# A change to a kernel

A Trainium2 kernel in raw Bass. Each change is traced through the code before it is run; then its result is given, and at the end why.

## The inputs

From the reference program:

~~~python
D_MODEL = 1024
BATCH = 1
SEQ = 512
DEPTH = 2
N_A_LAYERS = DEPTH // 2
N_B_LAYERS = DEPTH - N_A_LAYERS
EPS = 1e-5
N_MOD = 9
D_FF = 2816
FFN_HALF = 0.5
SSM_EXPAND = 2
D_INNER = SSM_EXPAND * D_MODEL
SSM_HEADDIM = 64
SSM_HEADS = D_INNER // SSM_HEADDIM
SSM_GROUPS = 8
SSM_STATE = 128
CONV_WIDTH = 4
CHUNK = 128
CONV_DIM = D_INNER + 2 * SSM_GROUPS * SSM_STATE
IN_PROJ_DIM = D_INNER + CONV_DIM + SSM_HEADS
ATT_HEADS = 16
KV_HEADS = 4
HEAD_DIM = 64
WINDOW = 128
kernel_name = "yoco_mamba2_swa_sink_macaron_adaln"
_drawn_inputs = setup_inputs
def setup_inputs(seed: int = 0) -> dict:
    key = jax.random.key(seed)
    ks = jax.random.split(key, 32)
    f32 = jnp.float32
    nrm = lambda k, shape, s: jax.random.normal(k, shape, f32) * s
    D = D_MODEL
    dt0 = jnp.exp(jax.random.uniform(ks[10], (N_A_LAYERS, SSM_HEADS), f32,
                                     np.log(1e-3), np.log(1e-1)))
    dt_bias = dt0 + jnp.log(-jnp.expm1(-dt0))
    return {
        "x": nrm(ks[0], (BATCH, SEQ, D), 1.0),
        "c": nrm(ks[1], (BATCH, D), 1.0),
        "ffn_norm_w": 1.0 + nrm(ks[2], (DEPTH, 2, D), 0.02),
        "ffn_w_gu": nrm(ks[3], (DEPTH, 2, D, 2 * D_FF), D ** -0.5),
        "ffn_w_down": nrm(ks[4], (DEPTH, 2, D_FF, D), D_FF ** -0.5),
        "mod_w": nrm(ks[5], (DEPTH, D, N_MOD * D), 0.5 * D ** -0.5),
        "mod_b": nrm(ks[6], (DEPTH, N_MOD * D), 0.02),
        "mix_norm_w": 1.0 + nrm(ks[7], (DEPTH, D), 0.02),
        "ssm_w_in": nrm(ks[8], (N_A_LAYERS, D, IN_PROJ_DIM), D ** -0.5),
        "ssm_conv_w": nrm(ks[9], (N_A_LAYERS, CONV_WIDTH, CONV_DIM), CONV_WIDTH ** -0.5),
        "ssm_conv_b": nrm(ks[11], (N_A_LAYERS, CONV_DIM), 0.02),
        "ssm_dt_bias": dt_bias,
        "ssm_a_log": jnp.log(jax.random.uniform(ks[12], (N_A_LAYERS, SSM_HEADS), f32, 1.0, 16.0)),
        "ssm_d": 1.0 + nrm(ks[13], (N_A_LAYERS, SSM_HEADS), 0.1),
        "ssm_norm_w": 1.0 + nrm(ks[14], (N_A_LAYERS, D_INNER), 0.02),
        "ssm_w_out": nrm(ks[15], (N_A_LAYERS, D_INNER, D), D_INNER ** -0.5),
        "kv_norm_w": 1.0 + nrm(ks[16], (D,), 0.02),
        "kv_mod_w": nrm(ks[17], (D, 2 * D), 0.5 * D ** -0.5),
        "kv_mod_b": nrm(ks[18], (2 * D,), 0.02),
        "w_kv": nrm(ks[19], (D, 2 * KV_HEADS * HEAD_DIM), D ** -0.5),
        "b_kv": nrm(ks[20], (2 * KV_HEADS * HEAD_DIM,), 0.02),
        "attn_w_q": nrm(ks[21], (N_B_LAYERS, D, ATT_HEADS * HEAD_DIM), D ** -0.5),
        "attn_b_q": nrm(ks[22], (N_B_LAYERS, ATT_HEADS * HEAD_DIM), 0.02),
        "attn_sinks": nrm(ks[23], (N_B_LAYERS, ATT_HEADS), 0.5),
        "attn_w_o": nrm(ks[24], (N_B_LAYERS, ATT_HEADS * HEAD_DIM, D), (ATT_HEADS * HEAD_DIM) ** -0.5),
        "attn_b_o": nrm(ks[25], (N_B_LAYERS, D), 0.02),
        "final_norm_w": 1.0 + nrm(ks[26], (D,), 0.02),
    }
def setup_inputs(seed=0):
    import zlib
    import numpy as np
    out = dict(_drawn_inputs(seed))
    spreads = {}
    factors = {'ffn_norm_w': 8.0,
     'mix_norm_w': 6.58,
     'ssm_conv_b': 21.217,
     'ssm_d': 200.0,
     'ssm_norm_w': 26.613,
     'kv_norm_w': 21.356,
     'kv_mod_b': 8.0,
     'b_kv': 64.0,
     'attn_b_q': 8.0,
     'attn_sinks': 200.0,
     'attn_b_o': 64.0,
     'final_norm_w': 23.397}
    for name, (base, spread) in spreads.items():
        noise = np.random.default_rng([zlib.crc32(name.encode()), seed]).standard_normal(out[name].shape)
        drawn = base * np.exp(spread * noise) if base else spread * noise
        out[name] = __import__('jax').numpy.asarray(drawn.astype(out[name].dtype))
    for name, factor in factors.items():
        out[name] = (out[name] * factor).astype(out[name].dtype)
    return out
~~~

## The kernel

This version passes the check below. Parts that the changes do not touch are left out, as marked.

~~~python
from contextlib import ExitStack
import concourse.bass as bass
from concourse import mybir
F32 = mybir.dt.float32
F32R = mybir.dt.float32r
ALU = mybir.AluOpType
ACT = mybir.ActivationFunctionType
AX = mybir.AxisListType
P = 128
D = 1024
T = 512
DT = D // P
# ... lines 13 to 21 left out
ONE = 1
SLAB = 8 * P
# ... lines 24 to 42 left out
 M_SH1B, M_SC1B, M_G1B, M_SHMB, M_SCMB, M_GMB, M_SH2B, M_SC2B, M_G2B) = range(20)
NMOD = 20
# ... lines 45 to 61 left out
def trunk(nc, w_stream, w_mod, w_first, w_dt, x_in, c_in, c_32_in, cols_in, ssm_cols_in, ssm_rows_in, att_rows_in, out):
    ctx = ExitStack()
    with ctx:
        def sem(name):
            return ctx.enter_context(nc.semaphore(name))
        def sb(stack, name, shape, dt=F32):
            return stack.enter_context(nc.sbuf_tensor(name, shape, dt))
        ones = sb(ctx, "ones", [P, P])
# ... lines 70 to 72 left out
        mod = sb(ctx, "mod", [P, NMOD, DT])
# ... lines 74 to 83 left out
        tmp = sb(ctx, "tmp", [P, 2, T])
        sumsq = sb(ctx, "sumsq", [P, T])
# ... lines 86 to 113 left out
                after = sb(r, "after", [P, P])
# ... lines 115 to 148 left out
        bank = [ctx.enter_context(nc.psum_tensor(f"bank{i}", [P, T], F32)) for i in range(8)]
# ... lines 150 to 161 left out
        mod_step, mod_col = sem("mod_step"), sem("mod_col")
        col_step = sem("col_step")
        half_done = sem("half_done")
        ss_step, sq_ready, x_ready, stat_done, rs_step = (
            sem("ss_step"), sem("sq_ready"), sem("x_ready"), sem("stat_done"), sem("rs_step"))
# ... lines 167 to 174 left out
        def prep_hi(act, b4, l, width=SLAB):
            s = l % RING
            act.wait_ge(raw_loaded[s], 16 * (b4 + l // RING) + 16)
            act.wait_ge(slab_used, 4 * b4 + l + 1)
            nc.scalar.activation(w_hi_sb[:, s, 0:width], raw[:, s, 0:width], ACT.Copy).then_inc(w_hi, 1)
        def prep_lo(dve, b4, l, width=SLAB):
            s = l % RING
            dve.wait_ge(w_hi, 4 * b4 + l + 1)
            nc.vector.tensor_tensor(w_lo_sb[:, s, 0:width], raw[:, s, 0:width], w_hi_sb[:, s, 0:width],
                                    ALU.subtract).then_inc(w_lo, 1)
# ... lines 185 to 197 left out
            mm.then_inc(slab_used, 1)
        half = (slice(0, T // 2), slice(T // 2, T))
        h_before = (0, 8, 24, 40, 56, 64, 80)
        PAIR = 5
# ... lines 202 to 208 stand in the diff
            return 4 * st - 2 if st else 0
        def use_pair_half(pe, b4, l, banks, m_hi, m_lo, hf, ready=None, stat=None):
            for k in range(8):
                if k == 6 and stat is not None:
# ... lines 213 to 237 left out
        def mod_block(dve, v, j, first=False):
# ... lines 239 to 244 left out
            to = mod[:, bass.ds(v, 1), j:j + 1].rearrange("p v j -> p (v j)")
            nc.vector.scalar_tensor_tensor(w, w, 1.0, c_row[:, :], ALU.mult, ALU.mult, accum_out=to).then_inc(mod_step, 1)
        def mod_collect(dve, v):
            dve.wait_ge(mod_step, 8 * v + 8)
            b = cols[:, COLS["modb"][0]:COLS["modb"][1]].rearrange("p (v j) -> p v j", j=DT)
            nc.vector.tensor_tensor(mod[:, v, :], mod[:, v, :], b[:, v, :], ALU.add).then_inc(mod_col, 1)
# ... lines 251 to 254 left out
        def square(act, st, j):
            act.wait_ge(x_ready, x_before(st) + j + 1)
            nc.scalar.activation(tmp[:, 0, :], x[:, j, :], ACT.Square).then_inc(sq_ready, 1)
        def square_half(act, st, hf):
            act.wait_ge(x_ready, x_before(st) + last_half(st, hf))
            nc.scalar.activation(tmp[:, 0, half[hf]], x[:, DT - 1, half[hf]], ACT.Square).then_inc(sq_ready, 1)
        def pair_square_half(act, hf):
            act.wait_ge(x_ready, x_before(PAIR) + 7 + 2 * hf)
            nc.scalar.activation(c_row[:, half[hf]], x[:, DT - 2, half[hf]], ACT.Square).then_inc(sq_ready, 1)
        def clear_sum(dve):
            nc.vector.memset(sumsq[:, :], 0.0)
            nc.vector.memset(tmp[:, 0, :], 0.0).then_inc(ss_step, 1)
        def add_square(dve, st, j):
            dve.wait_ge(sq_ready, ONE + x_before(st) + j)
            dve.wait_ge(ss_step, ss_before(st) + j + 1)
            nc.vector.tensor_tensor(sumsq[:, :], sumsq[:, :], tmp[:, 0, :], ALU.add).then_inc(ss_step, 1)
        def stat_tensor(pe, st, hf):
            pe.wait_ge(ss_step, ss_before(st + 1))
# ... lines 273 to 275 left out
            pe.wait_ge(sq_ready, ONE + x_before(st) + last_half(st, hf))
# ... lines 277 to 280 left out
        def rstd_scalar(act, st, hf=None):
# ... lines 282 to 287 left out
        def columns_vector(dve, count, sc, w):
            nc.vector.scalar_tensor_tensor(scale_col[:, :], mod[:, sc, :], 1.0, w, ALU.add, ALU.mult).then_inc(col_step, 1)
            dve.wait_ge(col_step, count)
# ... lines 291 to 294 left out
        def norm_vector(dve, st, hs, sh, hi, lo, hf=None, between=None):
# ... lines 296 to 298 left out
            def rest(j):
                dve.wait_ge(h_hi_ready, h0 + j + 1)
                nc.vector.scalar_tensor_tensor(lo[:, j, at], norm_tile(j, hf), mod[:, sh, j:j + 1], hi[:, j, at],
                                               ALU.add, ALU.subtract).then_inc(h_lo_ready, 1)
# ... lines 303 to 313 left out
        def norm_scalar(act, hs, sh, hi, hf=None, between=None):
            at = slice(0, T) if hf is None else half[hf]
            h0 = h_before[hs] + 8 * (hf or 0)
            for j in range(DT):
                act.wait_ge(t_ready, h0 + j + 1)
                nc.scalar.activation(hi[:, j, at], norm_tile(j, hf), ACT.Identity, bias=mod[:, sh, j:j + 1],
# ... lines 320 to 322 left out
        def first_norm_vector(dve):
# ... lines 324 to 327 left out
            def collect(g):
# ... lines 329 to 336 left out
                for v in (M_SH1A, M_SC1A):
                    made_in = bank[6 + g % 2][:, 0:2] if g and v == M_SH1A else mod[:, v, two]
                    op = nc.vector.tensor_tensor(mod[:, v, two], made_in, b[:, v, two], ALU.add)
# ... lines 340 to 343 left out
                    elif v == M_SC1A:
                        op.then_inc(first_step, 1)
                        dve.wait_ge(first_step, 1)
                    elif 2 * g + 2 == DT:
                        op.then_inc(mod_col, MOD_FIRST)
                op = nc.vector.scalar_tensor_tensor(scale_col[:, two], mod[:, M_SC1A, two], 1.0,
                                                    cols[:, w + 2 * g:w + 2 * g + 2], ALU.add, ALU.mult)
# ... lines 351 to 361 left out
            def rest(j):
                dve.wait_ge(h_hi_ready, j + 1)
                nc.vector.scalar_tensor_tensor(h_lo[:, j, :], norm_tile(j, None), mod[:, M_SH1A, j:j + 1], h_hi[:, j, :],
                                               ALU.add, ALU.subtract).then_inc(h_lo_ready, 1)
# ... lines 366 to 370 left out
            for b in range(DT // 2):
                if b:
                    sum_of(M_SC1A, 2 * b)
                    sum_of(M_SC1A, 2 * b + 1)
# ... lines 375 to 398 stand in the diff
            norm_scalar(act, hs, sh, hi, 1)
        def turn_over_vector(dve, st, hs, sh, hi, lo, n1, gate, late=False):
            def between(j):
                if j == 2 and late:
                    prep_lo(dve, n1 // 4, 1)
                if j == 2 and st == PAIR:
                    dve.wait_ge(slab_used, RING + n1 - 1)
                    pair_update_half(dve, 1)
                if j == 4:
                    dve.wait_ge(slab_used, RING + n1)
                    update_half(dve, bank[7], gate, 1)
            norm_vector(dve, st, hs, sh, hi, lo, 0, between)
            prep_lo(dve, n1 // 4, 2)
            prep_lo(dve, n1 // 4, 3)
            norm_vector(dve, st, hs, sh, hi, lo, 1)
        def pair_update_half(dve, hf):
            j = DT - 2
            nc.vector.scalar_tensor_tensor(x[:, j, half[hf]], bank[4][:, half[hf]], mod[:, M_GMB, j:j + 1],
                                           x[:, j, half[hf]], ALU.mult, ALU.add).then_inc(x_ready, 1)
        def update_half(dve, ps, gate, hf):
            nc.vector.scalar_tensor_tensor(x[:, DT - 1, half[hf]], ps[:, half[hf]], gate, x[:, DT - 1, half[hf]],
                                           ALU.mult, ALU.add).then_inc(x_ready, 1)
        def widths(l, spj):
            return 6 * P if spj == DOWN_SPJ and l % spj == spj - 1 else SLAB
        def last_tile_tensor(pe, n, spj, ps, m_hi, m_lo, ktiles, st, stat_after):
            for hf in range(2):
# ... lines 425 to 436 left out
                if hf == 0:
                    mm.then_inc(half_done, 1)
        def project_tensor(pe, n0, ktiles, spj, m_hi, m_lo, ready, st, stat_after):
            for j in range(DT - 1):
                if spj == 1 and j > 1:
                    pe.wait_ge(x_ready, x_before(st) + j - 1)
# ... lines 443 to 445 left out
            if spj == 1:
                pe.wait_ge(x_ready, x_before(st) + DT - 2)
            last_tile_tensor(pe, n0 + spj * (DT - 1), spj, (bank[5], bank[7]), m_hi, m_lo, ktiles, st, stat_after)
        def log_tables():
            nc.scalar.preload_act_table_set("natural_log")
        def silu_tables():
            nc.scalar.preload_act_table_set("silu_and_others")
        def project_scalar(act, n0, spj, st, last=False):
            log_tables()
            for j in range(DT):
                for s in range(spj):
                    l = j * spj + s + 2
                    if last and l >= DT * spj:
                        continue
                    if j < DT - 1 or l < spj * j + RING:
                        prep_hi(act, n0 // 4, l, widths(l, spj))
                if j < DT - 1:
                    square(act, st, j)
                else:
                    square_half(act, st, 0)
        def project_vector(dve, n0, spj, gate, st, last=False, mod0=None):
            clear_sum(dve)
            for j in range(DT):
                v = None if mod0 is None else mod0 + j // 2
                at = 5 * (j % 2)
                for s in range(spj):
# ... lines 472 to 474 left out
                    if last and l >= DT * spj:
                        continue
                    if j < DT - 1 or l < spj * j + RING:
                        prep_lo(dve, n0 // 4, l, widths(l, spj))
# ... lines 479 to 483 left out
                add_square(dve, st, j)
                if j < DT - 1:
                    dve.wait_ge(slab_used, RING + n0 + (j + 1) * spj)
                    nc.vector.scalar_tensor_tensor(x[:, j, :], bank[4 + j % 2][:, :], gate(j), x[:, j, :],
                                                   ALU.mult, ALU.add).then_inc(x_ready, 1)
                else:
                    dve.wait_ge(half_done, st)
                    update_half(dve, bank[5], gate(j), 0)
            if mod0 is not None:
                dve.wait_ge(mod_col, mod0 + MOD_DOWN)
        def ffn_turns(eng, mod0, turn, halved):
# ... lines 495 to 500 left out
            elif halved:
# ... lines 502 to 505 left out
            else:
                with eng.Fori(0, MOD_GU) as v:
                    for part in range(2):
                        turn(2 * v + part, mod0 + v, part)
                turn(turns - 1, None, 0)
        def down_mod(mod0):
            return None if mod0 is None else mod0 + MOD_GU
        def keep_warm(pe, count):
            for _ in range(count):
                nc.tensor.matmul(bank[7][:, 0:P], ones[:, :], ones[:, :], start=True, stop=True)
        def first_quad(pe):
            def pair_step(u, k):
                pe.wait_ge(h_lo_ready, k + 1)
                w = slice(k * P, (k + 1) * P)
                for l in range(2 * u, 2 * u + 2):
                    if k == 0:
                        pe.wait_ge(w_lo, l + 1)
                    mm = product3(bank[l][:, :], w_hi_sb[:, l, w], w_lo_sb[:, l, w], h_hi[:, k, :], h_lo[:, k, :],
                                  k == 0, k == 7)
                    if k == 7:
                        mm.then_inc(slab_used, 1)
            def shift_rows(b):
                pe.wait_ge(first_loaded[2 * b], 16)
                if b == 1:
                    pe.wait_ge(c_32_ready, 1)
                if b == 3:
                    pe.wait_ge(rows_copied, 1)
                w = first_mod[:, 2 * b:2 * b + 2, :].rearrange("p j d -> p (j d)")
                for k in range(DT):
                    g = slice(32 * (k % 4), 32 * (k % 4) + 32)
                    mm = nc.tensor.matmul(bank[4 + b % 2][g, 0:2 * P], c_32[:, k, :], w[:, k * 2 * P:(k + 1) * 2 * P],
                                          start=k < 4, stop=k >= 4)
                mm.then_inc(rows_made, 1)
            def shift_columns(b):
                pe.wait_ge(rows_copied, b)
                for t in range(2):
# ... lines 542 to 561 stand in the diff
                b4 = n0 // 4 + i
                ready = lambda j: pe.wait_ge(h_lo_ready, h_before[hs] + j + 1)
                if first and k == 0:
                    first_quad(pe)
                    pe.wait_ge(a_ready, ONE + 1)
                    return
                if first:
# ... lines 569 to 572 left out
                    pe.wait_ge(a_ready, ONE + FT * k + 1)
# ... lines 574 to 577 left out
            project_tensor(pe, n0 + GU_SLABS, FT, DOWN_SPJ, a_hi, a_lo,
                           lambda f: pe.wait_ge(a_lo_ready, ONE + FT * k + f + 1), st, 3)
        def ffn_scalar(act, k, n0, st, mod0=None, halved=False, last=False, between=None):
            def turn(i, v, part, first=False):
                b4 = n0 // 4 + i
                def preps(u):
                    prep_hi(act, b4, 2 * u + 2)
                    prep_hi(act, b4, 2 * u + 3)
                def leave(u):
                    f = 2 * i + u
                    act.wait_ge(slab_used, RING + 4 * b4 + 2 * u + 1)
                    act.wait_ge(a_ready, ONE + FT * k + f)
                    nc.scalar.activation(tmp[:, 0, :], bank[2 * u][:, :], ACT.Silu).then_inc(silu_done, 1)
                    act.wait_ge(a_ready, ONE + FT * k + f + 1)
                    nc.scalar.activation(a_hi[:, f, :], tmp[:, 1, :],
# ... lines 593 to 607 left out
        def ffn_vector(dve, k, n0, g, st, mod0, cols_before, halved=False, last=False, between=None):
            def turn(i, v, part, first=False):
# ... lines 610 to 619 left out
                def leave(u):
# ... lines 621 to 623 left out
                    dve.wait_ge(a_lo_ready, ONE + FT * k + f)
# ... lines 625 to 644 left out
            nc.vector.tensor_scalar(gate_col[:, :], mod[:, g, :], 0.5, None, ALU.mult).then_inc(col_step, 1)
# ... lines 646 to 699 left out
        def ssm_tensor(pe):
# ... lines 701 to 741 left out
            def group_stat(g):
                pe.wait_ge(gsum_ready, g + 1)
                nc.tensor.matmul(stat_bank(g), ones[:, :], zs[:, 0, :], start=True, stop=True).then_inc(gstat_done, 1)
            def group(g):
# ... lines 746 to 774 left out
                for c in range(NCH):
# ... lines 776 to 781 left out
                    else:
                        if c < 2:
                            pe.wait_ge(z_read, 2 * g + c + 1)
                            pe.wait_ge(y_lo_ready, ONE + 8)
# ... lines 786 to 795 left out
            for j in range(4):
                out_slab(4 + j, 8, out_bank(j), lambda f: pe.wait_ge(y_lo_ready, ONE + f + 1))
            for j in range(4, DT - 1):
                pe.wait_ge(x_ready, x_before(2) + (j - 3 if j < 6 else j - 1))
                for part in range(2):
                    out_slab(2 * j + part, 8 * part, out_bank(j))
            pe.wait_ge(x_ready, x_before(2) + DT - 2)
# ... lines 803 to 817 left out
        def conv_vector(dve, g, pp, t, ps):
            y = conv_tile(pp, t)
            dve.wait_ge(conv_init, 4 * g + t + 1)
            for back in range(1, 4):
                if back > 1:
                    dve.wait_ge(conv_step, 3 * (4 * g + t) + back - 1)
                nc.vector.scalar_tensor_tensor(y[:, back:], ps[:, 0:T - back], conv_cols(g, t, 3 - back),
                                               y[:, back:], ALU.mult, ALU.add).then_inc(conv_step, 1)
# ... lines 826 to 843 left out
        def ssm_scalar(act):
# ... lines 845 to 861 left out
            nc.scalar.activation(tmp[:, 1, 0:P], bank[6][:, 2 * P:3 * P], ACT.Copy).then_inc(rows_ready, 1)
            nc.scalar.activation(tmp[:, 1, P:2 * P], bank[6][:, 3 * P:4 * P], ACT.Exp).then_inc(rows_ready, 1)
            act.wait_ge(rows_ready, 2)
            act.dma_start(sums_rows.rearrange("c g (h l) -> (c g h) l", h=HPG), tmp[:, 1, 0:P]).then_inc(rows_stored, 16)
            act.dma_start(decay_rows.rearrange("g (n l) -> (g n) l", l=P), tmp[:, 1, P:2 * P]).then_inc(rows_stored, 16)
            def z_copy(g, t):
                act.wait_ge(slab_used, RING + S_IN + 4 + 6 * g + t + 1)
                if t == 0:
                    act.wait_ge(gstat_done, ONE + g)
# ... lines 871 to 892 left out
            def norm(g):
                act.wait_ge(gstat_done, ONE + g + 1)
# ... lines 895 to 902 left out
                elif g < last_group:
                    fall_exp(g + 1, 0)
                for t in range(2):
                    act.wait_ge(yn_ready, 2 * g + t + 1)
                    nc.scalar.activation(y_hi[:, 2 * g + t, :], tmp[:, t, :], ACT.Copy).then_inc(y_hi_ready, 1)
            def group(g):
                pp = g % 2
                first, last = g == 0, g == last_group
                l0 = 4 + 6 * g
                used = RING + S_IN + l0
                def scan(c):
                    falls(g, c)
                    fall_exp(g, c)
                def skip():
                    act.wait_ge(y_lo_ready, ONE + 2 * g)
# ... lines 918 to 921 left out
                    for t in range(2):
                        k = SSM_CONV + 2 * g + t
                        nc.scalar.activation(tmp[:, t, :], xs[:, pp, t, :], ACT.Copy,
# ... lines 925 to 927 left out
                def gated():
                    act.wait_ge(gate_ready, g + 1)
                    nc.scalar.activation(zs[:, :, :], tmp[:, :, :], ACT.Square).then_inc(gsq_ready, 1)
                if first:
                    scan(0)
                elif g == 1:
                    falls(1, 0)
                    norm(0)
# ... lines 936 to 947 stand in the diff
                    next_conv(2)
                for t in range(2):
                    act.wait_ge(z_read, 2 * g + t + 1)
                    nc.scalar.activation(zs[:, t, :], zs[:, t, :], ACT.Silu).then_inc(silu_z, 1)
                if last:
                    gated()
                    log_tables()
# ... lines 955 to 957 left out
                if first:
                    next_conv(3)
                    silu_tiles(act, g + 1, 1 - pp, range(2, 4))
                    prep_hi(act, n4, l0 + 8)
                    gated()
                    prep_hi(act, n4, l0 + 9)
                else:
                    prep_hi(act, n4, l0 + 8)
                    gated()
                    next_conv(3)
                    prep_hi(act, n4, l0 + 9)
# ... lines 969 to 971 left out
                    log_tables()
# ... lines 973 to 975 left out
            for j in range(DT):
                for l in ((6 + j,) if j < 4 else (2 * j + 2, 2 * j + 3)):
                    prep_hi(act, S_OUT // 4, l)
                if j < DT - 1:
                    square(act, 2, j)
                else:
                    square_half(act, 2, 0)
        def ssm_vector(dve):
# ... lines 984 to 992 left out
            nc.vector.tensor_scalar(from_mid[0:HDIM, :], upto[0:HDIM, :], -1.0, None, ALU.add).then_inc(from_mid_ready, 1)
            prep_lo(dve, n4, 4)
# ... lines 995 to 998 left out
            link(nc.vector.tensor_tensor(v.rearrange("p (c h) -> p c h", c=NCH),
                                         bank[5][:, 0:NCH * HEADS].rearrange("p (c h) -> p c h", c=NCH), bias, ALU.add))
# ... lines 1001 to 1037 left out
            def mix_parts(g, c):
                dve.wait_ge(turned, 4 * g + c + 1)
                xt = bank[4][:, 0:2 * P].rearrange("p (h d) -> p h d", h=HPG)
                dt = by_head(dt_tok, c, g).unsqueeze(2).broadcast_to([P, HPG, HDIM])
                nc.vector.tensor_tensor(gm_t[:, :], cb, upto[:, :], ALU.mult).then_inc(g_ready, 1)
                nc.vector.tensor_tensor(x_dt[:, :, :], xt, dt, ALU.mult)
                if c < NCH - 1:
                    dd = by_head(dd_tok, c, g).unsqueeze(2).broadcast_to([P, HPG, HDIM])
                    nc.vector.tensor_tensor(x_dec[:, :, :], xt, dd, ALU.mult)
                    nc.vector.tensor_copy(b_tok[:, :], bank[4][:, 2 * P:3 * P])
                if c:
                    d = decays[:, c - 1, :, :]
                    dve.wait_ge(decays_loaded, 16 * (g + 1))
                    nc.vector.tensor_tensor(d, d, bc[:, g % 2, 1, chunk[c]].unsqueeze(1).broadcast_to([P, HPG, P]),
                                            ALU.mult)
            def mix_decays(g, c):
                dve.wait_ge(g_ready, 4 * g + c + 1)
                dve.wait_ge(el_ready, 4 * g + c + 1)
                e = el[:, c % 2, :, :]
                nc.vector.tensor_tensor(e, e, gm_t[:, :].unsqueeze(1).broadcast_to([P, HPG, P]),
                                        ALU.mult).then_inc(mixed, 1)
            def group(g):
                pp = g % 2
                first, last = g == 0, g == last_group
                l0 = 4 + 6 * g
                def carry(c):
                    new = bank[6][:, 0:HPG * HDIM]
                    flat = state[:, :, :].rearrange("p q n -> p (q n)")
                    if c:
                        cd = cd_all[:, :].rearrange("p (g c h) -> p g c h", g=GROUPS, c=NCH)[:, g, c, :]
                        heads = flat.rearrange("p (h d) -> p h d", h=HPG)
                        dve.wait_ge(y_done, 4 * g + c + 1)
                        nc.vector.tensor_tensor(heads, heads, cd.unsqueeze(2).broadcast_to([P, HPG, HDIM]),
                                                ALU.mult).then_inc(state_step, 1)
                        dve.wait_ge(state_step, 2 * g + c)
                        dve.wait_ge(st_done, 3 * g + c + 1)
                        nc.vector.tensor_tensor(flat, flat, new, ALU.add).then_inc(state_ready, 1)
                    else:
                        dve.wait_ge(st_done, 3 * g + 1)
                        nc.vector.tensor_copy(flat, new).then_inc(state_ready, 1)
                    dve.wait_ge(state_ready, 3 * g + c + 1)
                def gather(c):
                    t = tmp[:, :, chunk[c]]
                    if c == 0:
                        dve.wait_ge(xd_ready, 2 * g + 2)
                    dve.wait_ge(y_done, 4 * g + c + 1)
                    nc.vector.tensor_tensor(t, t, y_bank(c), ALU.add).then_inc(y_step, 1)
                def next_conv(t):
                    conv_vector(dve, g + 1, 1 - pp, t, bank[t % 2])
                def gated():
                    dve.wait_ge(silu_z, 2 * g + 2)
                    dve.wait_ge(y_step, 4 * g + 4)
                    nc.vector.tensor_tensor(tmp[:, :, :], tmp[:, :, :], zs[:, :, :], ALU.mult).then_inc(gate_ready, 1)
                def add_squares():
                    dve.wait_ge(gsq_ready, g + 1)
                    nc.vector.tensor_tensor(zs[:, 0, :], zs[:, 0, :], zs[:, 1, :], ALU.add).then_inc(gsum_ready, 1)
                if g < 2:
                    mix_parts(g, 0)
                    mix_decays(g, 0)
                if g == 1:
                    norm(0)
# ... lines 1099 to 1110 stand in the diff
                gather(NCH - 1)
                gated()
                if last:
                    add_squares()
                elif first:
                    prep_lo(dve, n4, l0 + 8)
                    add_squares()
                    prep_lo(dve, n4, l0 + 9)
                    return
                else:
                    next_conv(2)
                    add_squares()
                    prep_lo(dve, n4, l0 + 8)
                    next_conv(3)
                    prep_lo(dve, n4, l0 + 9)
                    mix_parts(g + 1, 0)
                norm(g)
            def norm(g):
                dve.wait_ge(grs_step, 2 * g + 2)
                dve.wait_ge(gate_ready, g + 1)
                for t in range(2):
                    k = SSM_CONV + 16 + 2 * g + t
                    nc.vector.scalar_tensor_tensor(tmp[:, t, :], tmp[:, t, :], ssm_cols[:, k:k + 1],
                                                   rstd[:, :], ALU.mult, ALU.mult).then_inc(yn_ready, 1)
                if 0 < g < last_group:
                    mix_decays(g + 1, 0)
                for t in range(2):
                    dve.wait_ge(y_hi_ready, 2 * g + t + 1)
                    nc.vector.tensor_tensor(y_lo[:, 2 * g + t, :], tmp[:, t, :], y_hi[:, 2 * g + t, :],
# ... lines 1140 to 1142 left out
            dve.wait_ge(y_lo_ready, ONE + 16)
            clear_sum(dve)
            for j in range(DT):
                for l in ((6 + j,) if j < 4 else (2 * j + 2, 2 * j + 3)):
                    prep_lo(dve, S_OUT // 4, l)
                add_square(dve, 2, j)
                if j < DT - 1:
                    dve.wait_ge(slab_used, RING + S_OUT + (5 + j if j < 4 else 2 * j + 2))
                    nc.vector.scalar_tensor_tensor(x[:, j, :], out_bank(j), mod[:, M_GMA, j:j + 1], x[:, j, :],
                                                   ALU.mult, ALU.add).then_inc(x_ready, 1)
                else:
                    dve.wait_ge(half_done, 2)
                    update_half(dve, bank[1], mod[:, M_GMA, j:j + 1], 0)
# ... lines 1156 to 1182 left out
        def kv_vector(dve):
# ... lines 1184 to 1188 left out
            for l in range(2):
                nc.vector.tensor_tensor(v_all[:, 2 * l:2 * l + 2, :], bank[2 + l][:, :].rearrange("p (c d) -> p c d", c=2),
                                        att_rows[:, 0:KV * HDIM].unsqueeze(1).broadcast_to([P, 2, KV * HDIM]),
                                        ALU.add).then_inc(v_ready, 1)
# ... lines 1193 to 1197 left out
        early_done, early_added, late_done = sem("early_done"), sem("early_added"), sem("late_done")
        UNITS = 2 * DT
        EARLY = 6
# ... lines 1201 to 1204 left out
        def att_tensor(pe):
            n4 = S_Q // 4
            ready = lambda j: pe.wait_ge(h_lo_ready, h_before[5] + j + 1)
            def scores(u):
# ... lines 1209 to 1211 left out
                if hf == 0:
                    pe.wait_ge(q_ready, ONE + t + 1)
                if u:
                    pe.wait_ge(masked, ONE + 2 * u)
# ... lines 1216 to 1236 left out
            def values(u):
# ... lines 1238 to 1241 left out
                if hf == 0 and t < 2:
                    pe.wait_ge(q_ready, ONE + 3 + t)
                if hf == 0 and t > 1:
                    pe.wait_ge(o_lo_ready, ONE + t - 1)
# ... lines 1246 to 1257 left out
            def query_steps(t, k0, k1):
                if k0 == 0:
                    pe.wait_ge(w_lo, 4 * n4 + t + 1)
                    pe.wait_ge(q_ready, ONE + (t - 3 if t < 6 else t - 1))
# ... lines 1262 to 1267 left out
            def output_step(l, j, k, ps, start, stop):
                w = slice((j % 2 * 4 + k % 4) * P, (j % 2 * 4 + k % 4 + 1) * P)
                pe.wait_ge(o_lo_ready, ONE + k + 1)
                return product3(ps[:, :], w_hi_sb[:, l % RING, w], w_lo_sb[:, l % RING, w],
                                o_hi[:, k, :], o_lo[:, k, :], start, stop)
            def step(i):
# ... lines 1274 to 1277 left out
                if k == 0:
                    pe.wait_ge(w_lo, S_O + j // 2 + 1)
                    if j < 2:
                        pe.wait_ge(q_ready, ONE + 7 + j)
# ... lines 1282 to 1286 left out
            def late_steps(j, k0, k1):
                if k0 == 4:
                    pe.wait_ge(w_lo, S_O + EARLY // 2 + j // 2 + 1)
                    if j in (2, 3):
                        pe.wait_ge(early_added, EARLY - 3 + j)
                for k in range(k0, k1):
                    mm = output_step(EARLY // 2 + j // 2, j, k, bank[LATE[j]], k == 4, k == 7)
                if k1 == 8:
                    mm.then_inc(slab_used if j % 2 else late_done, 1)
# ... lines 1296 to 1308 left out
            for u in range(UNITS):
                turn(u)
                step(3 * u)
                if u + 3 < UNITS:
                    scores(u + 3)
                step(3 * u + 1)
# ... lines 1315 to 1323 stand in the diff
                    if hf == 0:
                        pe.wait_ge(w_lo, S_O + j + 1)
                        pe.wait_ge(x_ready, x_before(PAIR) + j - 5)
                    elif j == DT - 2:
                        pe.wait_ge(x_ready, x_before(PAIR) + 7)
                    ps = bank[(4, (5, 7)[hf])[j - (DT - 2)]][:, half[hf]]
                    for k in range(8):
# ... lines 1331 to 1334 left out
                        if hf == 1 and j == DT - 2 and k == 3:
                            stat_tensor(pe, PAIR, 0)
                    mm.then_inc(slab_used if hf else late_done if j == DT - 2 else half_done, 1)
        def att_scalar(act):
# ... lines 1339 to 1357 left out
            def output_hi(t):
                act.wait_ge(o_done, ONE + 2 * t + 2)
# ... lines 1360 to 1363 left out
            prep_hi(act, n4, 4)
            prep_hi(act, n4, 5)
# ... lines 1366 to 1369 left out
            for u in range(UNITS):
# ... lines 1371 to 1377 left out
                if u in PREP_AT:
                    prep_hi(act, n4, PREP_AT[u])
                if u < DT:
                    act.wait_ge(gb_step, 1)
                    nc.scalar.activation(x[:, u, :], x[:, u, :], ACT.Identity, bias=gb_o[:, u:u + 1]).then_inc(gb_step, 1)
# ... lines 1383 to 1397 stand in the diff
            b = COLS["b_q"][0]
            sinks = att_rows[:, KV * HDIM:]
            nc.vector.tensor_scalar(bq8[:, :], cols[:, b:b + DT], HDIM ** -0.5, None, ALU.mult).then_inc(bq_ready, 1)
            nc.vector.tensor_tensor(gb_o[:, :], mod[:, M_GMB, :], col("b_o"), ALU.mult).then_inc(gb_step, 1)
            nc.vector.tensor_scalar(less_sinks[:, :], sinks, -1.0, None, ALU.mult)
            def mask_and_max(u):
# ... lines 1404 to 1408 left out
                for ab in range(2):
                    dve.wait_ge(scored, ONE + 2 * u + ab + 1)
                    nc.vector.tensor_tensor(probs[:, u % 4, 2 * ab:2 * ab + 2, :].rearrange("p b k -> p (b k)")[:, lo:],
                                            bank[4 + ab][:, lo:], mask[:, :, :].rearrange("p b k -> p (b k)")[:, lo:],
                                            ALU.add).then_inc(masked, 1)
                dve.wait_ge(masked, ONE + 2 * u + 2)
# ... lines 1415 to 1420 left out
                nc.vector.tensor_tensor(four(2), by_tile(sinks), four(1), ALU.add).then_inc(max_step, 1)
            def normalise(u):
# ... lines 1423 to 1425 left out
                nc.vector.tensor_tensor(st[:, 4, :], st[:, 3, :], st[:, 2, :], ALU.add).then_inc(den_step, 1)
# ... lines 1427 to 1437 left out
            def add_early(j):
# ... lines 1439 to 1444 left out
                nc.vector.scalar_tensor_tensor(x[:, j, :], bank[j % 2][:, :], mod[:, M_GMB, j:j + 1], x[:, j, :],
                                               ALU.mult, ALU.add).then_inc(early_added, 1)
            prep_lo(dve, n4, 4)
            dve.wait_ge(att_consts, 6)
            mask_and_max(0)
            prep_lo(dve, n4, 5)
            mask_and_max(1)
            normalise(0)
            for u in range(UNITS):
# ... lines 1454 to 1459 left out
                if u in (9, 10, 11, 13, 14):
                    add_early((9, 10, 11, 13, 14).index(u))
                if u - 1 in PREP_AT:
                    prep_lo(dve, n4, PREP_AT[u - 1])
# ... lines 1464 to 1483 stand in the diff
                    dve.wait_ge(late_done, j // 2 + 1)
# ... lines 1485 to 1490 stand in the diff
        def _(sp):
            def load_first(m):
                sp.dma_start(first_mod[:, m, :], w_mod[m]).then_inc(first_loaded[m], 16)
            sp.dma_start(c_32[:, :, :].rearrange("p k m -> p (k m)"), c_32_in).then_inc(c_32_loaded, 16)
# ... lines 1495 to 1588 left out
        def _(pool):
            nc.gpsimd.memset(ones[:, :], 1.0).then_inc(slab_used, RING)
# ... lines 1591 to 1624 left out
        def _(act):
            act.wait_ge(c_32_loaded, 16)
            nc.scalar.activation(c_32[:, :, :], c_32[:, :, :], ACT.Silu).then_inc(c_32_ready, 1)
            for j in range(DT):
                act.wait_ge(x_loaded if j < 4 else x_rest_loaded, 16)
                nc.scalar.activation(first_sq[:, j, :], x[:, j, :], ACT.Square).then_inc(first_sq_ready, 1)
# ... lines 1631 to 1783 left out
~~~

## The check

Each version is built for the chip and then run in the instruction-level simulator with its race detector on. The run must end, and the outputs must be finite and agree with the reference within bounds. A version can fail by a data race, a semaphore race, a deadlock, NaN or inf, wrong values, a read of memory that it has not written, or a refusal by the build. The simulator fills memory that was never written with NaN and refuses most reads of bytes that still belong to an earlier tile.

## Change 1, to the kernel above

~~~diff
--- before.py
+++ after.py
@@ -202,7 +202,7 @@
         def x_before(st):
             return 9 * (st - 1) + (st > PAIR)
         def ss_before(st):
-            return 9 * (st - 1) - (st > PAIR)
+            return 9 * (st - 1) - 2 * (st > PAIR)
         def last_half(st, hf):
             return 8 + hf * (2 if st == PAIR else 1)
         def rs_before(st):
@@ -375,24 +375,30 @@
                     collect(b)
                 scaled(2 * b)
                 scaled(2 * b + 1)
-                if b < 2:
-                    prep_lo(dve, 0, 2 * b)
+                if b == 0:
+                    prep_lo(dve, 0, 0)
                 rest(2 * b)
-                if b < 2:
-                    prep_lo(dve, 0, 2 * b + 1)
+                if b == 0:
+                    prep_lo(dve, 0, 1)
                 rest(2 * b + 1)
+                if b == 1:
+                    prep_lo(dve, 0, 2)
+                    prep_lo(dve, 0, 3)
         def turn_over_scalar(act, st, hs, sh, hi, n1, late=False):
             def between(j):
                 if j == 0 and late:
                     prep_hi(act, n1 // 4, 1)
+                if j == 2 and late:
+                    prep_hi(act, n1 // 4, 2)
                 if j == 3 and st == PAIR:
                     pair_square_half(act, 1)
-                if j == 3:
-                    log_tables()
                 if j == 4:
                     square_half(act, st, 1)
-                if j in (5, 6):
-                    prep_hi(act, n1 // 4, j - 3)
+                if j == DT - 1:
+                    if not late:
+                        prep_hi(act, n1 // 4, 2)
+                    prep_hi(act, n1 // 4, 3)
+                    log_tables()
             rstd_scalar(act, st, 0)
             norm_scalar(act, hs, sh, hi, 0, between)
             rstd_scalar(act, st, 1)
@@ -542,20 +548,23 @@
                     mm = nc.tensor.matmul(bank[6 + b % 2][:, t:t + 1], shift_row[:, b % 2, t * P:(t + 1) * P],
                                           spare[:, 16:17], start=True, stop=True)
                 mm.then_inc(shift_turned, 1)
+            shift_rows(1)
             pair_step(0, 0)
-            shift_rows(1)
+            shift_columns(1)
             pair_step(0, 1)
-            shift_columns(1)
-            for b in range(2, DT // 2 + 1):
-                for k in (2 * b - 2, 2 * b - 1):
-                    more = b < DT // 2 and k % 2 == 0
-                    pair_step(0, k)
-                    if more:
-                        shift_rows(b)
-                    pair_step(1, k - 2)
-                    if more:
-                        shift_columns(b)
-            pair_step(1, 6)
+            keep_warm(pe, 12)
+            pair_step(0, 2)
+            shift_rows(2)
+            pair_step(0, 3)
+            shift_columns(2)
+            pair_step(1, 0)
+            pair_step(1, 1)
+            shift_rows(3)
+            pair_step(1, 2)
+            shift_columns(3)
+            for k in range(4, 8):
+                pair_step(0, k)
+                pair_step(1, k - 1)
             pair_step(1, 7)
         def ffn_tensor(pe, k, n0, hs, st, mod0=None, halved=False):
             def turn(i, v, part, first=False):
@@ -936,12 +945,14 @@
                 else:
                     z_copy(g, 0)
                 skip()
+                if g == 1:
+                    scan(1)
                 for c in range(NCH):
                     if c == 1:
                         z_copy(g, 1)
                     if c > 1 and not last:
                         next_conv(c - 2)
-                    if c:
+                    if c > 1 or c and g != 1:
                         scan(c)
                     prep_hi(act, n4, l0 + c + 4)
                 if not last:
@@ -1099,12 +1110,19 @@
                 for c in range(NCH):
                     if c > 1 and not last:
                         next_conv(c - 2)
-                    if c:
+                    if c == 1 and g == 1:
+                        carry(0)
+                        mix_parts(1, 1)
+                        gather(0)
+                        mix_decays(1, 1)
+                        prep_lo(dve, n4, l0 + 4)
+                    elif c:
                         carry(c - 1)
                         gather(c - 1)
                         mix_parts(g, c)
                         mix_decays(g, c)
-                    prep_lo(dve, n4, l0 + c + 4)
+                    if c or g != 1:
+                        prep_lo(dve, n4, l0 + c + 4)
                 if first:
                     next_conv(2)
                     next_conv(3)
@@ -1315,9 +1333,9 @@
                 step(3 * u + 2)
                 values(u)
             for k0, k1 in ((4, 7), (7, 8)):
-                for j in range(4):
+                for j in range(2):
                     late_steps(j, k0, k1)
-            for j in range(4, EARLY):
+            for j in range(2, EARLY):
                 late_steps(j, 4, 8)
             for hf in range(2):
                 for j in (DT - 2, DT - 1):
@@ -1383,15 +1401,15 @@
             output_hi(DT - 1)
             log_tables()
             prep_hi(act, n4, 14)
-            for j in range(DT):
-                if j in (2, 4, 6):
-                    prep_hi(act, n4, 14 + j // 2)
-                if j < EARLY:
-                    square(act, PAIR, j)
-                elif j == EARLY:
-                    pair_square_half(act, 0)
-                else:
-                    square_half(act, PAIR, 0)
+            for j in range(EARLY):
+                act.wait_ge(x_ready, x_before(PAIR) + j + 1)
+                nc.scalar.activation(tmp[:, j % 2, :], x[:, j, :], ACT.Square).then_inc(sq_ready, 1)
+                if j == 2:
+                    prep_hi(act, n4, 15)
+            pair_square_half(act, 0)
+            square_half(act, PAIR, 0)
+            prep_hi(act, n4, 16)
+            prep_hi(act, n4, 17)
         PREP_AT = {0: 6, 2: 7, 3: 8, 4: 9, 6: 10, 8: 11, 11: 12, 14: 13}
         def att_vector(dve):
             n4 = S_Q // 4
@@ -1464,20 +1482,13 @@
             add_early(EARLY - 1)
             output_lo(DT - 1)
             prep_lo(dve, n4, 14)
-            clear_sum(dve)
+            nc.vector.memset(sumsq[:, :], 0.0).then_inc(ss_step, 1)
             dve.wait_ge(early_added, EARLY)
-            for j in range(DT):
-                if j in (2, 4, 6):
-                    prep_lo(dve, n4, 14 + j // 2)
-                if j == DT - 1:
-                    dve.wait_ge(half_done, PAIR)
-                    update_half(dve, bank[5], mod[:, M_GMB, j:j + 1], 0)
-                    break
-                add_square(dve, PAIR, j)
-                if j == EARLY:
-                    dve.wait_ge(late_done, EARLY // 2 + 1)
-                    pair_update_half(dve, 0)
-                    continue
+            def add_late_square(j):
+                dve.wait_ge(sq_ready, ONE + x_before(PAIR) + j + 1)
+                dve.wait_ge(ss_step, ss_before(PAIR) + j + 1)
+                nc.vector.tensor_tensor(sumsq[:, :], sumsq[:, :], tmp[:, j % 2, :], ALU.add).then_inc(ss_step, 1)
+            for j in range(EARLY):
                 if j % 2:
                     dve.wait_ge(slab_used, RING + S_O + EARLY // 2 + j // 2 + 1)
                 else:
@@ -1485,6 +1496,17 @@
                 late = bank[4 + j] if j < 2 else bank[j - 2]
                 nc.vector.scalar_tensor_tensor(x[:, j, :], late[:, :], mod[:, M_GMB, j:j + 1], x[:, j, :],
                                                ALU.mult, ALU.add).then_inc(x_ready, 1)
+                if j:
+                    add_late_square(j - 1)
+                if j == 2:
+                    prep_lo(dve, n4, 15)
+            dve.wait_ge(late_done, EARLY // 2 + 1)
+            pair_update_half(dve, 0)
+            add_late_square(EARLY - 1)
+            dve.wait_ge(half_done, PAIR)
+            update_half(dve, bank[5], mod[:, M_GMB, DT - 1:DT], 0)
+            prep_lo(dve, n4, 16)
+            prep_lo(dve, n4, 17)
         mods0 = MOD_FIRST
         mods1 = MOD_FIRST + MOD_FFN
         @block.sync
~~~

### Trace

1. Hunks in order.
 - `ss_before`: the term after PAIR goes from -1 to -2 (`ss_step`).
 - `first_norm_vector`: `prep_lo` of slabs 2 and 3 moves after `rest(3)` (`w_lo`).
 - `turn_over_scalar`: `prep_hi` 2 and 3 and `log_tables` move (`w_hi`, ACT tables).
 - `first_quad`: the order of `pair_step`, `shift_rows` and `shift_columns` changes, and `keep_warm(pe, 12)` is added (banks 0-7, bank 7 for the warmers).
 - `ssm_scalar` and `ssm_vector`, g == 1: `scan(1)` goes earlier, `mix_parts(1, 1)` goes before `gather(0)`, `prep_lo` l0+4 goes later (`el`, `gm_t`, `x_dt`, `x_dec`).
 - `att_tensor`: only j = 0, 1 keep the split late steps.
 - `att_scalar`/`att_vector`: squares alternate between `tmp[:, 0]` and `tmp[:, 1]`, `clear_sum` becomes one memset, preps 15-17 move.

2. `ss_before`. Stages 1-4 give 9 increments each, 36 in all. PAIR (5) now gives one for the memset and six for `add_late_square(0..5)`, total 43. `stat_tensor` waits `ss_before(6)` = 45 - 2 = 43. Stage 6 ends at 52, and `ss_before(7)` = 54 - 2 = 52. The counts match.

3. `sq_ready` in PAIR: six full squares, pair half 0, last half 0, then pair half 1 and last half 1 in the turn-over make 10. `x_before` adds 9 plus the one for `st > PAIR`. `last_half(5, 0)` = 8 is reached after the eighth. Matches.

4. Are the alternating `tmp` slots overwritten too early? Square 2 writes slot 0 after `x_ready` +3. On DVE, update 2 follows `add_late_square(0)`, issued in trip 1, which reads slot 0. Square 5 writes slot 1 after update 5, issued after `add_late_square(3)`. `square_half(act, PAIR, 0)` waits +8, after `add_late_square(4)` in trip 5. VectorE is a strict FIFO, and the consumer waits on a later completion. The removed `memset(tmp[:, 0, :])` fed only the old add with j = 0; the first new add waits `sq_ready` for square 0. `sumsq` is zeroed by a memset that increments `ss_step` itself, and `add_late_square(0)` waits 37. These accesses are ordered.

5. Late steps. j = 2 waits `early_added` 5 and j = 3 waits 6, covering banks 0 and 1. `late_done` rises at j = 0, 2, 4, then for the pair tile: 4 = `EARLY // 2 + 1`. Slab 15: ACT preps it after square 2, which needs `x_ready` +3, which needs late tile 2 only; that tile uses slab 12. PE first needs slab 15 for hf 0, j = 7. Slabs 16 and 17 are prepped after `square_half`, while hf 1 on PE does not read them. No cycle shows.

6. Turn-over. With `late`, `prep_hi` order is 1, 2, 3; without it, 2, 3. ACT's order keeps the slab meaning of the `w_hi` counts; DVE's `prep_lo` 2 and 3 come after the first half-norm. At j == 7, `prep_hi` 3 waits for `slab_used` `n1 + RING`, already implied by the j == 4 update. At j == 2, `prep_hi` 2 waits for the last tile's next-to-last slab. The lines of `last_tile_tensor` are left out, but its printed waits name no result of ACT's j == 2. `log_tables` still precedes `rstd_scalar(act, st, 1)`, and the work in between is Identity, Square and Copy.

7. `first_quad`, progress. `pair_step(0, 0)` needs `h_lo_ready` 1 and `w_lo` 1, 2, all from DVE trip b = 0. `shift_columns(1)` then lets `collect(1)` run in b = 1. `pair_step(0, 3)` needs `rest(3)` of b = 1. `shift_columns(2)` follows, needed by b = 2. `pair_step(1, 0)` needs `w_lo` 3 and 4, produced right after `rest(3)` and before `collect(2)`. From the printed lines this advances; the ACT side of this phase is left out.

8. `first_quad`, banks. Pair steps use banks 0-3. `shift_rows(1)` uses bank 5. `shift_columns(b)` writes `bank[6 + b % 2][:, t:t + 1]`: for b = 1 that is bank 7, columns 0 and 1. The new `keep_warm` runs `nc.tensor.matmul(bank[7][:, 0:P], ones[:, :], ones[:, :], start=True, stop=True)`, so it writes bank 7, columns 0-127, twelve times with the value 128. Has the reader of columns 0:2 finished by then?

9. The reader is in `collect(g)`: `made_in = bank[6 + g % 2][:, 0:2] if g and v == M_SH1A`. For g = 1 it is bank 7, columns 0:2, feeding a VectorE `tensor_tensor`. `collect(b)` stands under `if b:` at the head of trip b = 1, hence after `rest(0)` and `rest(1)` of trip 0 and after two `sum_of` calls. PE's sequence is `shift_columns(1)`, `pair_step(0, 1)`, `keep_warm`. The only wait of `pair_step(0, 1)` is `pe.wait_ge(h_lo_ready, 2)`, met by `rest(1)` of trip 0, which comes before `collect(1)`. `keep_warm` has no wait. Nothing puts the PSUM read before these writes. The first wait on PE reached from trip 1 is `h_lo_ready` 3 in `pair_step(0, 2)`, after the warmers.

10. Could the order be saved by PE's own sequence? It only orders the PE writes among themselves, so the warmers land after the turned columns. DVE's read may fall before, during or after them. The Trainium skill's PSUM page says a TensorE write and a VectorE read of one bank and quadrant at once raise a collision, even at different addresses. Here the bytes overlap too. If the read comes late, the shift columns for tiles 2 and 3 become 128 instead of the modulation sums.

11. SSM group 1. `mix_parts(1, 1)` now writes `x_dt` after `carry(0)`, which waits `st_done`, and before `gather(0)` waits `y_done`. Whether the y matmul of chunk 0 precedes the state matmul or the turn on PE is in lines left out, so this stays open. `el` slots and `mixed` counts keep their order 0, 1, 2, 3; `prep_lo` l0+4 still precedes l0+5.

12. Weighing. The attention rewrite balances in every count. The warmers in bank 7 are unordered with `collect(1)` on every schedule, early in the kernel, and the race detector is on. Wrong values would be the consequence only if the detector let it through. The open `x_dt` question is later and weaker. The forecast is a data race in PSUM bank 7.

Verdict before the run: it fails with a data race (chance of passing: 4 in 100).

### Result

The version failed with a data race.

~~~text
PsumBankConflict: PSUM bank conflict (core 0): DVE READ(bank7) and the earlier PE WRITE(bank7) both use PSUM bank 7, partitions 0-31, and nothing orders them: the earlier instruction is PE instruction #75 and engine DVE is only synchronized with PE instructions through #60.
Prior Instruction I-6186 :  PE Matmult out=[dt.float32@bank7_set:[[512, 128], [1, 128]]] in=[dt.float32@ones_set:[[128, 128], [1, 128]], dt.float32@ones_set:[[128, 128], [1, 128]]] start_tensor_calc=True stop_tensor_calc=True tile_size=(128, 128) tile_position=(0, 0) 
Current Instruction I-3039 : DVE TensorTensor wait:S[mod_step]>=6 out=[dt.float32@mod_set+2:[[160, 128], [1, 2]]] in=[dt.float32@bank7_set:[[512, 128], [1, 2]], dt.float32@cols_set+2:[[242, 128], [1, 2]]] op=AluOpType.add 
~~~

## Trying a fix

Steps 8 and 9 found it. The DVE TensorTensor reading bank7 into mod_set+2 is `collect(1)`; the prior PE Matmult on ones_set is a warmer, #75, beyond the synchronized #60. The warmers need a bank already read; bank 5 is released by `rows_copied` 1.

~~~diff
--- before.py
+++ after.py
@@ -517,7 +517,7 @@
         def down_mod(mod0):
             return None if mod0 is None else mod0 + MOD_GU
-        def keep_warm(pe, count):
+        def keep_warm(pe, count, ps=bank[7]):
             for _ in range(count):
-                nc.tensor.matmul(bank[7][:, 0:P], ones[:, :], ones[:, :], start=True, stop=True)
+                nc.tensor.matmul(ps[:, 0:P], ones[:, :], ones[:, :], start=True, stop=True)
         def first_quad(pe):
             def pair_step(u, k):
@@ -553,5 +553,5 @@
             shift_columns(1)
             pair_step(0, 1)
-            keep_warm(pe, 12)
+            keep_warm(pe, 12, bank[5])
             pair_step(0, 2)
             shift_rows(2)
~~~

`shift_columns(1)` waits `rows_copied` 1 before the warmers, so the row copy has left bank 5, and `shift_rows(3)` later overwrites it in PE order with `start` set. `collect(1)` keeps bank 7 to itself, and the warmers keep their place. No count changes. The risk is a later fault that the first one hid, above all the reuse of `x_dt` in group 1 of step 11; a pass is the likelier outcome. Chance of passing: 74 in 100.

The patched version passed the check.

The run confirms the pair in bank 7 and that the warmers in bank 5 race with nothing the detector sees; the patched version was not run on a chip. The patch cures the fault, keeps all twelve warmers in place and adds no wait. That `rows_copied` 1 marks the end of the read of bank 5 rests on the copy's left-out lines. Step 11's `x_dt` reuse was not tested alone.

## Why change 1 failed

The PSUM page asks for an order between two engines on one bank and quadrant. `shift_turned`, whose wait on VectorE stands in left-out lines, orders `shift_columns(1)` before the read, but does not hold back later TensorE writes. Before the change, the next printed write to bank 7 was `shift_columns(3)`, behind `h_lo_ready` waits that `collect(1)` precedes. A chip is exposed: the page gives error 1004 and wrong reads for a collision, and a late read would find 128 (not run).

The trace in hindsight. The forecast was right, and by the real cause; steps 8 and 9 decided it.

Step 5 is false in "which needs late tile 2 only": `x_ready` +3 also needs the updates of late tiles 0 and 1, which VectorE makes first. No cycle follows from that. Its "slab 12" rests on slab constants left out.

Steps 6, 7 and 11 lean partly on left-out lines. Step 11 left `x_dt` open; the patched version keeps that reordering, and the simulator found nothing there, which leaves the chip unsettled. The `ss_step` and `sq_ready` counts of steps 2 and 3 recount correctly: 43, 52 and 10.

To carry over. When a TensorE write, a dummy warm-up matmul included, is added or moved, list the VectorE and ScalarE accesses still due to the bank and quadrants that it writes and that wait for no signal from TensorE at or after that write, and find a wait on TensorE before it that passes only after those accesses, or choose a bank that has none; a signal from TensorE to the reader does not hold back later TensorE writes.
